# A change to a kernel

A Trainium2 kernel in Tile. Each change is traced through the code before it is run; then its result is given, and at the end why.

## The inputs

From the reference program:

~~~python
D_MODEL = 1024
BATCH = 1
SEQ = 2048
DEPTH = 1
DEC_BATCH = 8
DEC_SEQ = 8
PAST_LEN = 8192
PAGE_SIZE = 128
HEAD_DIM = 64
N_ATT_HEADS = 8
N_KV_HEADS = 4
Q_PER_KV = N_ATT_HEADS // N_KV_HEADS
D_ATT = N_ATT_HEADS * HEAD_DIM
D_KV = N_KV_HEADS * HEAD_DIM
ROT_DIM = HEAD_DIM // 4
ROPE_THETA = 500000.0
DILATED_GROUPS = ((128, 1), (512, 4), (2048, 16))
MAX_WINDOW = max(w for w, _ in DILATED_GROUPS)
ATT_BLOCK = 128
ATT_SCALE = HEAD_DIM ** -0.5
NEG_BIG = -1e30
SSM_HEAD_DIM = 64
N_SSM_HEADS = 8
D_SSM = N_SSM_HEADS * SSM_HEAD_DIM
SSM_GROUPS = 2
HEADS_PER_SSM_GROUP = N_SSM_HEADS // SSM_GROUPS
D_STATE = 128
CONV_WIDTH = 4
SSD_CHUNK = 128
D_XBC = D_SSM + 2 * SSM_GROUPS * D_STATE
D_MIX = D_ATT + D_SSM
IN_SPLITS = (D_ATT, D_ATT + D_KV, D_ATT + 2 * D_KV, D_ATT + 2 * D_KV + D_SSM,
             D_ATT + 2 * D_KV + D_SSM + D_XBC)
D_IN_PROJ = D_ATT + 2 * D_KV + D_SSM + D_XBC + N_SSM_HEADS
D_FF = 4 * D_MODEL
RMS_EPS = 1e-5
~~~

The reference program's inputs, by name, type and shape:

~~~text
x_prompt: float32 [1, 2048, 1024]
x_sample: float32 [8, 8, 1024]
cache_k: float32 [1, 8, 2048, 4, 64]
cache_v: float32 [1, 8, 2048, 4, 64]
state_conv: float32 [1, 8, 3, 1024]
state_ssm: float32 [1, 8, 8, 64, 128]
w_in: float32 [1, 1024, 2568]
w_out: float32 [1, 1024, 1024]
conv_w: float32 [1, 4, 1024]
conv_b: float32 [1, 1024]
dt_bias: float32 [1, 8]
a_log: float32 [1, 8]
d_skip: float32 [1, 8]
ssm_norm: float32 [1, 512]
norm_mix: float32 [1, 1024]
norm_mlp: float32 [1, 1024]
w_up: float32 [1, 1024, 4096]
w_down: float32 [1, 4096, 1024]
norm_final: float32 [1024]
~~~

## The kernel

This version passes the check below. Parts that the changes do not touch are left out, as marked.

~~~python
from contextlib import ExitStack
import numpy as np
import concourse.bass as bass
import concourse.bass_isa as bass_isa
import concourse.tile as tile
from concourse import mybir
F32 = mybir.dt.float32
F32R = mybir.dt.float32r
AF = mybir.ActivationFunctionType
ALU = mybir.AluOpType
AX = mybir.AxisListType
PSUM = bass.MemoryType.PSUM
DRAM = bass.MemoryType.DRAM
P = 128
D = 1024
KT = D // P
S = 2048
NB = 8
BS = 256
DB, DT = 8, 8
DS = 32
NH, NKV, HD = 8, 4, 64
NV = NKV * HD + 8
SB = 512
NSB = S // SB
NEG = -1e30
EPS = 1e-5
FF = 4096
NC = S // P
NEWP = 1280
GR = 4
XQ = 6
NBX = BS + DS
GW = 4
XG = 3
STEP = (None, 0, 2, 4, 5, 7, 8, 10, 12, 13, 15, 15, 15, 15, 15, 15)
LATE = 6
NBC = 2
HB = 4
SBF = 5
VB = 1
NBY = 2
NBZ = 2
NBE = 2
W4 = 4
SM = (0, 0, 0, 32)
NB2 = BS + max(SM)
WORK = ('', 'sb', 'ba', 'b')
LEAD = 4
COPY = 4
def plan(*legs):
    out, slot, done = [0] * 64, 0, 0
    for slots, n in legs:
        for i in range(slots):
            out[slot + i] = done + (i + 1) * n // slots
        slot, done = slot + slots, done + n
    return out[:slot] + [done] * (64 - slot)
PLAN = (plan((10, 10), (46, 48)), plan((38, 48), (18, 26)), plan((56, 48)))
OG = 3
AQ = ('xn', 'ac', 'o3', 'z', 'xz')
FUP = 2
TAIL = 4
YS = 3
MERGE = True
SQB = 1
HSB = 2
AMB = 4
WRB = 4
# ... lines 69 to 76 left out
class K:
    pass
# ... lines 79 to 87 left out
def build(nc, tc, ctx, I, O, dbg=None, stop=None):
    dbg = dbg or {}
    k = K()
    k.steps = []
    dq = lambda g: nc.scalar if g in AQ else nc.sync
    cp = ctx.enter_context(tc.tile_pool(name="const", bufs=1))
    dr = ctx.enter_context(tc.tile_pool(name="scr", bufs=1, space=DRAM))
# ... lines 95 to 101 left out
    g_mix = cp.tile([P, KT], F32, name="g_mix")
# ... lines 103 to 105 left out
    k_s = [dr.tile([NKV, HD, 2, 2, SB], F32, name=f"k_s{s}") for s in range(2)]
    qs_s = dr.tile([NH, HD, DB * DT], F32, name="qs_s")
    ks_s = dr.tile([NKV, HD, DB * DT], F32, name="ks_s")
    v3_s = dr.tile([S, 3, NKV, P], F32, name="v3_s")
    v_s, dv1_s, dv2_s = (v3_s[:, j] for j in range(3))
    xz_s = dr.tile([12, P, S], F32, name="xz_s")
    xzs_s = dr.tile([12, P, DB * DT], F32, name="xzs_s")
    o12_s = dr.tile([NKV, P, NSB, 2 * SB], F32, name="o12_s")
    o3_s = dr.tile([NKV, P, NSB * 2, 16, 32], F32, name="o3_s")
    den_s = [dr.tile([NKV, NSB, 2 * SB], F32, name=f"den_s{j}") for j in range(3)]
    p1x = ExitStack()
    wp = p1x.enter_context(tc.tile_pool(name="w", bufs=1, reuse_waits="tile", side="right"))
# ... lines 118 to 130 left out
    pn = K()
# ... lines 132 to 136 left out
    def load_w(src, pool=None, rp=None, after=None):
        if rp is None:
            raw = yp.tile([P, 4 * NBX], F32, tag="xq", name="raw", bufs=XQ)[:, :D].rearrange("p (k m) -> p k m", k=KT)
        else:
            raw = gp.tile([P, KT, P], F32, tag=rp, name="raw")
        nc.sync.dma_start(raw, src)
        pl, nb = (pool, 2) if pool else (wp, GW)
        hi = pl.tile([P, KT, P], F32R, tag="wh", name="wh", bufs=nb)
        lo = pl.tile([P, KT, P], F32R, tag="wl", name="wl", bufs=nb)
        behind(split(nc, hi, lo, raw), after)
        return hi, lo
    def mm3(ps, wh, wl, xh, xl, n, m=None):
        for kk in range(KT):
# ... lines 150 to 153 left out
            k.zl = nc.tensor.matmul(ps, wl(kk), xh(kk), start=False, stop=kk == KT - 1)
        return f
    def rstd(pool, ss, n, scale, extra=None, ps=None, o=0):
# ... lines 157 to 168 left out
        for (t0, t1, w) in [(0, 2, P)] + [(t, t + 1, w) for t, w in cut[2:]]:
            k.rc = nc.vector.tensor_scalar(rc[:w, t0:t1], ps[:w, z + t0:z + t1], scale, EPS, op0=ALU.mult, op1=ALU.add)
            nc.gpsimd.tensor_tensor(rc[:w, t0:t1], rc[:w, t0:t1], half_neg[:w].to_broadcast([w, t1 - t0]), op=ALU.pow)
# ... lines 172 to 176 left out
    g1x = ExitStack()
    gp = g1x.enter_context(tc.tile_pool(name="g1", bufs=1, reuse_waits="tile"))
    pa = g1x.enter_context(tc.tile_pool(name="pa", bufs=3, space=PSUM, reuse_waits="tile"))
    px1 = g1x.enter_context(tc.tile_pool(name="px1", bufs=1, space=PSUM, reuse_waits="tile"))
# ... lines 181 to 201 left out
    def prep_x(i):
# ... lines 203 to 206 left out
        for q in range(4):
            sq = gp.tile([P, 2 * NBX], F32, tag="sq", name="sq", bufs=SQ1).rearrange("p (a n) -> p a n", a=2)[:, :, :n]
            nc.scalar.activation(sq, xr[q], AF.Square)
            if q == 0:
                eng.tensor_tensor(ss, sq[:, 0], sq[:, 1], op=ALU.add)
            else:
                for kk in range(2):
                    eng.tensor_tensor(ss, ss, sq[:, kk], op=ALU.add)
        rs = rstd(gp, ss, n, 1.0 / D, None, px1.tile([P, 512], F32, tag="r", name="ps_r", bufs=2))
        xn_t[i] = []
        for q in range(4):
            xq = gp.tile([P, 2, 2, NBX], F32R, tag="xq", name="xq", bufs=8)[:, :, :, :n]
            for kk in range(2):
                nc.vector.scalar_tensor_tensor(xr[q][:, kk], xr[q][:, kk], g_mix[:, 2 * q + kk:2 * q + kk + 1], rs,
                                               op0=ALU.mult, op1=ALU.mult)
            k.px = split(nc, xq[:, 0], xq[:, 1], xr[q])
            dq('xn').dma_start(xn_s[i][q], xq.bitcast(F32))
            xn_t[i].append(xq)
    rawz = [gp.tile([P, 4 * NBX], F32, tag="xq", name="rawz", bufs=8)[:, :D].rearrange("p (k m) -> p k m", k=KT)
            for _ in range(4)]
    wz = [[gp.tile([P, KT, P], F32R, tag=f"z{j}", name=f"wz{j}", bufs=4) for j in range(2)] for _ in range(4)]
# ... lines 228 to 235 left out
    for m in range(2, 6):
        wq.append(load_w(I["wqk"][m], gp if m >= 4 else None, f"st{m}", k.px))
    wvh, wvl = [], []
    rawv = [gp.tile([P, 4, NBX], F32, tag="xr", name="rawv", bufs=3)[:, :, :NV] for _ in range(2)]
# ... lines 240 to 249 left out
    for i in range(NB):
# ... lines 251 to 254 left out
        if half == 0:
            for m in range(6):
                stage[m] = gp.tile([P, 2, SB], F32R, tag=f"st{m}", name=f"st{m}")
# ... lines 258 to 262 left out
        def qk_part():
            for m in range(6):
# ... lines 265 to 285 left out
                if m < 4:
                    if m == 0:
                        nc.vector.tensor_tensor(t1, t1, sw, op=ALU.add)
# ... lines 289 to 293 left out
                    if i < 2:
                        qsm = gp.tile([P, DS], F32, tag="qsm", name="qsm", bufs=2)
                        nc.scalar.activation(qsm, src[:, BS:], AF.Copy, scale=0.125)
                        if m == 0:
                            for h2 in range(2):
                                dq('qs').dma_start(qs_s[:, 8 * h2:8 * h2 + 8, ssl], qsm[64 * h2:64 * h2 + 64])
                        else:
                            dq('qs').dma_start(qs_s[:, 16 * m:16 * m + 16, ssl], qsm)
                    if half == 1:
                        sg = stage[m].bitcast(F32)
                        if m == 0:
                            for h2 in range(2):
                                dq('q').dma_start(q_s[s // 2][:, 8 * h2:8 * h2 + 8, s % 2], sg[64 * h2:64 * h2 + 64])
                        else:
                            for h in range(NH):
                                dq('q').dma_start(q_s[s // 2][h, 16 * m:16 * m + 16, s % 2], sg[16 * h:16 * h + 16])
                else:
                    kf = gp.tile([P, NBX], F32, tag="kf", name="kf", bufs=2)[:, :n]
                    j = m - 4
                    if m == 4:
                        for r0 in (0, 64):
                            nc.vector.tensor_tensor(kf[r0:r0 + 32], t1[r0:r0 + 32], sw[r0:r0 + 32], op=ALU.add)
# ... lines 316 to 321 left out
                    dq('kT').dma_start(O["kT"][j, :, i * BS:(i + 1) * BS], kf[:, :BS])
                    if i < 2:
                        ks = kf[:, BS:]
                        if m == 4:
                            for h2 in range(2):
                                dq('qs').dma_start(ks_s[:, 8 * h2:8 * h2 + 8, ssl], ks[64 * h2:64 * h2 + 32])
                                dq('qs').dma_start(ks_s[2 * h2:2 * h2 + 2, 16:32, ssl], ks[64 * h2 + 32:64 * h2 + 64])
                        else:
                            dq('qs').dma_start(ks_s[:, 32:64, ssl], ks)
                    if half == 1:
                        sg = stage[m].bitcast(F32)
                        if m == 4:
                            for h2 in range(2):
                                for g in range(NKV):
                                    r0 = 64 * h2 + 8 * g
                                    dq('k').dma_start(k_s[s // 2][g, 8 * h2:8 * h2 + 8, s % 2], sg[r0:r0 + 8])
                                for e in range(2):
                                    r0 = 64 * h2 + 32 + 16 * e
                                    dq('k').dma_start(k_s[s // 2][2 * h2 + e, 16:32, s % 2], sg[r0:r0 + 16])
                        else:
                            for g in range(NKV):
                                dq('k').dma_start(k_s[s // 2][g, 32:64, s % 2], sg[32 * g:32 * g + 32])
        def v_part():
# ... lines 345 to 347 left out
            for (o, p0, mrows, c) in tiles:
# ... lines 349 to 351 left out
                for kk in range(KT):
# ... lines 353 to 355 left out
                    nc.tensor.matmul(ps, xl, wvh[kk // 2][:, kk % 2], start=False, stop=kk == KT - 1)
# ... lines 357 to 359 left out
                if c == NC:
                    dq('vs').dma_start(O["vnew"][pv], vf[:, :NV - 8])
                    continue
                rows = slice(c * P, (c + 1) * P)
                v4 = vf[:, :NV - 8].rearrange("p (g d) -> p g d", g=NKV)
                dq('vO').dma_start(O["v"][rows], vf[:, :NV - 8])
                v_t[c] = v4
                vhl = gp.tile([P, 3, NKV, 2, HD], F32R, tag="vhl", name="vhl", bufs=2)
                nj = 1 + (c >= 1) + (c >= 4)
                for j, back in enumerate((0, 1, 4)[:nj]):
                    src = v4
                    if back:
                        src = gp.tile([P, NKV, HD], F32, tag="dv", name="dv", bufs=2)
                        nc.gpsimd.tensor_tensor(src, v_t[c - back], v4, op=ALU.subtract)
                    split(nc, vhl[:, j, :, 0], vhl[:, j, :, 1], src)
                dq('v3').dma_start(v3_s[rows, :nj].rearrange("t j g d -> t j (g d)"),
                                  vhl[:, :nj].rearrange("p j g h d -> p j (g h d)").bitcast(F32))
        def z_part(i):
            n, xn = nblk(i), xn_t.pop(i)
            for m in range(4):
# ... lines 380 to 385 left out
                dq('z').dma_start(xz_s[8 + m, :, i * BS:(i + 1) * BS], ev[:, :BS])
                if i < 2:
                    dq('z').dma_start(xzs_s[8 + m, :, i * DS:(i + 1) * DS], ev[:, BS:])
# ... lines 389 to 396 left out
    room = [[gp.tile([P, 4, NBX], F32, tag="xr", name="small", bufs=3).rearrange("p k n -> p (k n)"), 0] for _ in range(2)]
# ... lines 398 to 403 left out
    ac_s = dr.tile([NC, 8, P], F32, name="ac_s")
    acs_s = dr.tile([8, 64], F32, name="acs_s")
    dtb = gp.tile([P, 8], F32, name="dtb")
    behind(nc.sync.dma_start(dtb, I["dtb"].to_broadcast([P, 8])), k.gate)
    Aneg = gp.tile([P, 8], F32, name="Aneg")
    behind(nc.sync.dma_start(Aneg, I["alog"].to_broadcast([P, 8])), k.gate)
# ... lines 410 to 424 left out
    nc.vector.tensor_tensor(x_, dt_all, dtb[:, None, :].to_broadcast([P, NC + 1, 8]), op=ALU.add)
# ... lines 426 to 429 left out
    nc.vector.tensor_scalar(w_, e_, 2.0, None, op0=ALU.add)
    nc.vector.reciprocal(w_, w_)
# ... lines 432 to 436 left out
    for n in (15, 13, 11, 9, 7, 5, 3):
        nc.vector.scalar_tensor_tensor(fl(q_), fl(q_), 1.0 / n, fl(t_), op0=ALU.add, op1=ALU.mult)
    nc.vector.scalar_tensor_tensor(fl(q_), fl(q_), 1.0, fl(w_), op0=ALU.add, op1=ALU.mult)
    nc.vector.tensor_scalar(x_, x_, 0.0, None, op0=ALU.max)
    nc.vector.scalar_tensor_tensor(fl(dtv), fl(q_), 2.0, fl(x_), op0=ALU.mult, op1=ALU.add)
    dA = small([P, NC + 1, 8])
    nc.vector.tensor_tensor(dA, dtv, Aneg[:, None, :].to_broadcast([P, NC + 1, 8]), op=ALU.mult)
# ... lines 444 to 460 left out
    nc.vector.tensor_tensor(dAm, dA[:64, NC][:, None, :].to_broadcast([64, DB, 8]),
                            bmask[:, :, None].to_broadcast([64, DB, 8]), op=ALU.mult)
# ... lines 463 to 474 left out
    dq('ac').dma_start(ac_s.rearrange("c h t -> (c h) t"), acT)
# ... lines 476 to 479 left out
    dq('ac').dma_start(acs_s, acTs)
    g1x.close()
    yp = p1x.enter_context(tc.tile_pool(name="g2", bufs=1, reuse_waits="tile", side="right"))
    pg = p1x.enter_context(tc.tile_pool(name="pg", bufs=2, space=PSUM, reuse_waits="tile", side="right"))
    if stop == "g1":
        p1x.close()
# ... lines 486 to 489 left out
    hp = ctx.enter_context(tc.tile_pool(name="hst", bufs=1))
    atx = ExitStack()
    at = atx.enter_context(tc.tile_pool(name="at", bufs=1, reuse_waits="tile"))
    atqx = ExitStack()
    atq = atqx.enter_context(tc.tile_pool(name="atq", bufs=1, reuse_waits="tile"))
    pb = atx.enter_context(tc.tile_pool(name="pb", bufs=2, space=PSUM, reuse_waits="tile"))
    m1 = at.tile([P, SB], mybir.dt.uint8, name="m1")
    m2 = at.tile([P, SB], mybir.dt.uint8, name="m2")
    m3 = at.tile([P, 2 * NSB, 1, 32], F32, name="m3")
# ... lines 499 to 506 left out
    nc.vector.tensor_copy(rows_r[:, 0:96], zeros[:, 0:96])
    nc.vector.tensor_copy(rows_r[:, 96:128], ones_r.bitcast(F32)[:, 0:32])
    nc.vector.tensor_copy(rows_r[:, 128:224], zeros[:, 0:96])
    def bank1(ps):
        return ps.rearrange("p (h z b) -> p h z b", h=2, z=16)
    def bank2(ps):
        return ps.rearrange("p (h m r b) -> p h m r b", h=2, m=4, r=2)
    def bank3(ps):
        return ps.rearrange("p (a z b) -> p a z b", a=8, z=2)
    def flat(a):
        return a.rearrange("p h z b -> p (h z b)")
    def half3(a, zh):
        return a.rearrange("p (h z b) -> p h (z b)", h=2, z=16)[:, :, 256 * zh:256 * zh + 256]
    def chunk1(a, c):
        return a[:, :, :, 8 * c:8 * c + 8]
    def chunk2(a, r):
        return a.rearrange("p h (m r) b -> p h m r b", r=4)[:, :, :, r]
    def pair2(a, half):
        return a.rearrange("p h (m r) b -> p (h m) (r b)", r=4)[:, :, 64 * half:64 * half + 64]
    class G:
        pass
    qt = atq.tile([P, NSB, 2, 16, 32], F32R, name="qt")
    kA = atq.tile([P, S], F32R, name="kA")
    kB = atq.tile([P, S], F32R, name="kB")
    def att_load(g, G_=None, parts=(0, 1)):
        if G_ is None:
            G_ = G()
            G_.qt, G_.kA, G_.kB = qt, kA, kB
        for sj in parts:
            ss = slice(2 * sj, 2 * sj + 2)
            for hl in range(2):
                sl = slice(64 * hl, 64 * hl + 64)
                for h_, kt in enumerate((kA, kB)):
                    nc.sync.dma_start(kt[sl, 2 * sj * SB:2 * (sj + 1) * SB].rearrange("p (s c) -> p s c", s=2).bitcast(F32),
                                      k_s[sj][g, :, :, h_])
                for j in range(2):
                    nc.sync.dma_start(qt[sl, ss, j].rearrange("p s z b -> p s (z b)").bitcast(F32), q_s[sj][2 * g + j, :, :, hl])
        return G_
    def qk(G_, ps, items):
        first = True
        for (ksl, mv, ov) in items:
            for kt in (G_.kA, G_.kB):
                k.mm = nc.tensor.matmul(ov, kt[:, ksl], mv, start=first, stop=False, skip_group_check=True)
                first = False
    def att_qk3(G_):
        G_.S3 = [at.tile([P, NSB, 2, 8, 32], F32, tag="S3", name="S3", bufs=4) for _ in range(2)]
        G_.S3v = [t.rearrange("p s h z b -> p (s h) z b") for t in G_.S3]
        q3 = G_.qt.rearrange("p s h z b -> p (s h) z b")
        for z0 in range(0, 16, 2):
            ps = pb.tile([P, 512], F32, tag="qk", name="ps_qk3", bufs=3)
            qk(G_, ps, [(slice(z0 + e, S, 16), q3[:, :, z0 + e], bank3(ps)[:, :, e]) for e in range(2)])
            nc.vector.tensor_tensor(G_.S3v[z0 // 8][:, :, z0 % 8:z0 % 8 + 2], bank3(ps),
                                    m3.to_broadcast([P, 2 * NSB, 2, 32]), op=ALU.add)
    def att_a(G_, g, s):
        T = G()
        T.g, T.s = g, s
        rows = slice(s * SB, (s + 1) * SB)
        qv = G_.qt[:, s]
        T.A = []
# ... lines 566 to 606 left out
        T.V1 = at.tile([P, 4, P], F32R, tag="V1", name="V1", bufs=VB)
        T.V2 = at.tile([P, 4, P], F32R, tag="V2", name="V2", bufs=VB)
        T.dV1 = at.tile([P, 4, P], F32R, tag="dV1", name="dV1", bufs=VB)
        T.dV2 = at.tile([P, 4, P], F32R, tag="dV2", name="dV2", bufs=VB)
# ... lines 611 to 622 left out
        T.M = at.tile([P, 2 * SB], F32, tag="w4", name="M", bufs=W4)
        nc.vector.tensor_tensor(T.M, flat(T.A[0]), flat(T.A[1]), op=ALU.max)
# ... lines 625 to 637 left out
    def att_b(G_, T):
        g, s = T.g, T.s
        psd = pb.tile([P, 512], F32, tag="den", name="ps_den", bufs=1)
        for n, A in enumerate(T.A):
# ... lines 642 to 649 left out
        for grp, A in enumerate(T.A):
            V, dV = (T.V1, T.dV1) if grp == 0 else (T.V2, T.dV2)
            for half in range(2):
# ... lines 653 to 688 left out
                else:
                    ov = pair2(O12, half)
                    nc.vector.tensor_tensor(ov, ov, ps.rearrange("p (a b) -> p a b", a=8), op=ALU.add)
        dq('o12L' if g == 3 and s == 3 else 'o12').dma_start(o12_s[g, :, s], flat(O12))
        den = den_out(psd)
        q = dq('denL' if g == 3 and s == 3 else 'den')
        q.dma_start(den_s[0][g, s].rearrange("(x f b) -> f x b", f=2, b=16), den[0:64:32].rearrange("f (x b) -> f x b", b=16))
        q.dma_start(den_s[1][g, s].rearrange("(x f b) -> f x b", f=2, b=64), den[64:128:32].rearrange("f (x b) -> f x b", b=64))
    def att_c(G_, g):
        for z0 in range(0, 16, 4):
# ... lines 699 to 717 left out
            dq('o3L' if g == 3 else 'o3').dma_start(o3_s[g, :, :, z0:z0 + 4], O3)
            if z0 % 8 == 4:
                den = den_out(psd)
                nc.sync.dma_start(den_s[2][g].rearrange("s (h c f b) -> c f (s h) b", h=2, c=2, f=4)[z0 // 8],
# ... lines 722 to 731 left out
    def g2(grp, ws, i, xn, step):
        n = nblk(i)
        for m in range(grp, grp + GR):
# ... lines 735 to 738 left out
            if m == grp and step is not None:
                behind(f, k.steps[step])
            ev = yp.tile([P, NBX], F32, tag="ev", name="ev", bufs=2)[:, :n]
            nc.scalar.activation(ev, ps, AF.Copy)
            dq('xz').dma_start(xz_s[m, :, i * BS:(i + 1) * BS], ev[:, :BS])
            if i < 2:
                dq('xz').dma_start(xzs_s[m, :, i * DS:(i + 1) * DS], ev[:, BS:])
            yield
    def cload(nm, shape):
        t = cp.tile(shape, F32, name=nm)
        behind(nc.sync.dma_start(t, I[nm]), k.gate)
        return t
    convw = cload("convw", [P, 8, 4])
    convb = cload("convb", [P, 8])
    dskip = cload("dskip", [P, 4])
    normw = cload("normw", [P, 4])
    g_mlp = cload("g_mlp", [P, KT])
    g_fin = cload("g_fin", [P, KT])
    for t in (convw, convb, normw):
        nc.vector.tensor_scalar(t, t, 0.5, None, op0=ALU.mult)
    G_ = att_load(0, None, (0,))
    ws0 = [load_w(I["wxz"][m]) for m in range(GR)]
    xq0 = load_xn(0)
    att_load(0, G_, (1,))
    T = att_a(G_, 0, 0)
    for step in range(NKV * NSB):
        g, s = divmod(step, NSB)
        Gn, Tn = G_, None
        if step + 1 < NKV * NSB:
            g1, s1 = divmod(step + 1, NSB)
            if s1 == 0:
                Gn = att_load(g1)
            Tn = att_a(Gn, g1, s1)
        att_b(G_, T)
        if s == NSB - 1:
            att_c(G_, g)
        G_, T = Gn, Tn
    for i in range(NB):
        for _ in g2(0, ws0, i, load_xn(i) if i else xq0, STEP[i]):
            pass
    ws4 = [load_w(I["wxz"][m]) for m in range(4, 8)]
    def xbc(lo, hi):
        for i in range(lo, hi):
            yield from g2(4, ws4, i, load_xn(i), STEP[8 + i])
    for _ in xbc(0, 8 - LATE):
        pass
# ... lines 785 to 790 stand in the diff
        for nm, t in (("o12_s", o12_s), ("o3_s", o3_s), ("xzs_s", xzs_s)):
            if nm in dbg:
                nc.sync.dma_start(dbg[nm], t)
        return
    c2 = ctx.enter_context(tc.tile_pool(name="c2", bufs=1, reuse_waits="tile"))
    pm = ctx.enter_context(tc.tile_pool(name="pm", bufs=3, space=PSUM, reuse_waits="tile"))
    pd = ctx.enter_context(tc.tile_pool(name="pd", bufs=2, space=PSUM, reuse_waits="tile"))
    k.rot = 0
    def psm(name):
        return pm.tile([P, 512], F32, tag="m", name=name)
    def psd(name):
        return pd.tile([P, 512], F32, tag="pd", name=name)
    smx = [c2.tile([P, KT, DB * DT], F32R, name=f"smx{j}") for j in range(2)]
    r_s = dr.tile([NKV, NSB, 2 * SB], F32, name="r_s")
    h_s = [dr.tile([KT, P, 2, NB2], F32, name=f"h_s{T}") for T in range(4)]
    sp = ctx.enter_context(tc.tile_pool(name="ssd", bufs=1, reuse_waits="tile"))
    w0 = ctx.enter_context(tc.tile_pool(name="w0", bufs=1, reuse_waits="tile"))
    k.wi = 0
    def load_wm(src):
        def ring(tag, name, n, dt):
            pl, nb = (w0, W0) if k.wi % n < W0 else (mp, n - W0)
            return pl.tile([P, 4, P], dt, tag=tag, name=name, bufs=nb)
        raw = ring("raw", "raw_m", WRB, F32)
        k.wd = nc.sync.dma_start(raw, src)
        hi = ring("wh", "wm_h", WHB, F32R)
        lo = ring("wl", "wm_l", WHB, F32R)
        k.at["ACT"] = nc.scalar.activation(hi, raw, AF.Copy)
        nc.vector.tensor_tensor(lo, raw, hi.bitcast(F32), op=ALU.subtract)
# ... lines 819 to 839 stand in the diff
        lo_t = 0 if c else 3
        if c == 0:
            nc.vector.memset(xc[:, :, 0:3], 0.0)
        nc.sync.dma_start(xc[:, :, lo_t:], xz_s[0:8].rearrange("m p t -> p m t")[:, :, c * P - 3 + lo_t:(c + 1) * P])
        ar = te.tile([P, 8, P], F32, tag="ar", name="ar", bufs=nb)
        nc.sync.dma_start(ar, ac_s[c:c + 1].to_broadcast([P, 8, P]))
        L.xc, L.ar = xc, ar
        def late():
            L.zt = te.tile([P, 4, P], F32, tag="zt", name="zt", bufs=NBZ if nb > 1 else 1)
            nc.sync.dma_start(L.zt, xz_s[8:12].rearrange("m p t -> p m t")[:, :, c * P:(c + 1) * P])
            L.ea = te.tile([P, 4, P], F32, tag="ea", name="ea", bufs=NBE if nb > 1 else 1)
            yield
            for e in range(2):
                nc.sync.dma_start(L.ea[64 * e:64 * e + 64], ac_s[c:c + 1, e::2].to_broadcast([64, 4, P]))
            yield
        L.late = late()
        if nb > 1:
# ... lines 857 to 862 stand in the diff
        cv = te.tile([P, 8, P], F32, tag="cv", name="cv", bufs=nb)
        nc.gpsimd.affine_select(ar, ar, pattern=[[0, 8], [1, P]], compare_op=ALU.is_ge, fill=NEG, base=0,
                                channel_multiplier=-1)
        for m in range(8):
            nc.scalar.activation(cv[:, m], xc[:, m, 3:], AF.Identity, scale=convw[:, m, 3:4], bias=convb[:, m:m + 1])
            for tap in range(3):
                nc.vector.scalar_tensor_tensor(cv[:, m], xc[:, m, tap:tap + P], convw[:, m, tap:tap + 1], cv[:, m],
                                               op0=ALU.mult, op1=ALU.add)
            if m % 2:
                next(L.late, None)
                yield
                for h in range(m - 1, m + 1):
                    nc.scalar.activation(ar[:, h], ar[:, h], AF.Exp, bias=nacum[:, c, h:h + 1])
        zt, ea = L.zt, L.ea
        nc.scalar.activation(ea, ea, AF.Exp)
        th = xc.rearrange("p m t -> p (m t)")[:, :8 * P]
        nc.scalar.activation(th, f1(cv), AF.Tanh)
        nc.vector.scalar_tensor_tensor(f1(cv), th, 1.0, f1(cv), op0=ALU.add, op1=ALU.mult)
        nc.scalar.activation(y, zt, AF.Tanh, scale=0.5)
        nc.vector.scalar_tensor_tensor(f1(zt), f1(y), 1.0, f1(zt), op0=ALU.add, op1=ALU.mult)
        yield
        px = psm("ps_xt")
        for m in range(4):
            nc.tensor.transpose(px[:, m * P:(m + 1) * P], cv[:, m], ident)
        x8 = px.rearrange("p (h d) -> p h d", h=8)
        xdt = tx.tile([P, 8, HD], F32, tag="xdt", name="xdt", bufs=nb)
        xw = tx.tile([P, 8, HD], F32, tag="xw", name="xw", bufs=nb)
        nc.vector.tensor_tensor(xdt, x8, dtv[:, c, :, None].to_broadcast([P, 8, HD]), op=ALU.mult)
        nc.vector.tensor_tensor(xw, x8, wend[:, c, :, None].to_broadcast([P, 8, HD]), op=ALU.mult)
# ... lines 892 to 896 left out
        bt = tx.tile([P, 2, P], F32, tag="bt", name="bt", bufs=nb)
        nc.scalar.activation(bt, pbt[:, :256].rearrange("p (g n) -> p g n", g=2), AF.Copy)
        yield
        cb = pbt[:, 256:].rearrange("p (g n) -> p g n", g=2)
        for g in range(2):
            nc.vector.tensor_tensor(ar[:, 4 * g:4 * g + 4], ar[:, 4 * g:4 * g + 4],
                                    cb[:, g:g + 1].to_broadcast([P, 4, P]), op=ALU.mult)
        py = psm("ps_y")
        for h in range(8):
            nc.tensor.matmul(py[64 * (h % 2):64 * (h % 2) + 64, (h // 2) * P:(h // 2) * P + P], xdt[:, h], ar[:, h],
                             start=True, stop=True, skip_group_check=True)
        py4 = py.rearrange("p (m t) -> p m t", m=4)
        if st.h is not None:
            po = psm("ps_yo")
            for m in range(4):
                nc.tensor.matmul(po[:, m * P:(m + 1) * P], st.h[:, m * P:(m + 1) * P], cv[:, 6 + m // 2],
                                 start=True, stop=True, skip_group_check=True)
            nc.vector.tensor_tensor(ea, po.rearrange("p (m t) -> p m t", m=4), ea, op=ALU.mult)
            nc.vector.tensor_tensor(y, py4, ea, op=ALU.add)
# ... lines 916 to 922 left out
        if st.h is not None:
            nc.gpsimd.tensor_tensor(hn.rearrange("p (h d) -> p h d", h=8), st.h.rearrange("p (h d) -> p h d", h=8),
                                    cdec[:, c, :, None].to_broadcast([P, 8, HD]), op=ALU.mult)
            nc.vector.tensor_tensor(hn, hn, pst, op=ALU.add)
        else:
            nc.scalar.activation(hn, pst, AF.Copy)
        st.h = hn
        yield
        for m in range(4):
            nc.vector.scalar_tensor_tensor(y[:, m], cv[:, m], dskip[:, m:m + 1], y[:, m], op0=ALU.mult, op1=ALU.add)
        nc.gpsimd.tensor_tensor(y, y, zt, op=ALU.mult)
        yield
        sq = tx.tile([P, 4, P], F32, tag="xw", name="sq2", bufs=nb)
        nc.scalar.activation(sq, y, AF.Square)
        nc.gpsimd.tensor_tensor(sq[:, 0::2], sq[:, 0::2], sq[:, 1::2], op=ALU.add)
        pr_ = psm("ps_ss")
        rc = tx.tile([P, 2], F32, tag="rc", name="rc_s", bufs=nb)
        dg = tx.tile([P, 2, P], F32, tag="rb", name="dg_s", bufs=nb)
        for g in range(2):
            nc.tensor.matmul(pr_[:, 508 + g:509 + g], sq[:, 2 * g], ones[:, 0:1], start=True, stop=True, skip_group_check=True)
        nc.vector.tensor_scalar(rc, pr_[:, 508:510], 1.0 / 1024, EPS, op0=ALU.mult, op1=ALU.add)
        nc.gpsimd.tensor_tensor(rc, rc, half_neg.to_broadcast([P, 2]), op=ALU.pow)
        for g in range(2):
            nc.scalar.activation(dg[:, g], ident, AF.Copy, scale=rc[:, g:g + 1])
        nc.tensor.matmul(pr_[:, :256], ones, f1(dg), start=True, stop=True, skip_group_check=True)
# ... lines 948 to 951 left out
        split(nc, mix[0][:, 4:, a, o:o + P], mix[1][:, 4:, a, o:o + P], y)
        yield
    def merge_load(s, i, nc, tx):
        pr, j = divmod(i, 2)
        parts = []
        rd = tx.tile([P, SB], F32, tag="rd", name="rd")
        def loads():
            for src in (o12_s, o3_s):
                for part in range(2):
                    t = tx.tile([P, SB], F32, tag="am", name="am", bufs=4)
# ... lines 962 to 968 left out
                    yield
            for e in range(2):
                nc.sync.dma_start(rd[64 * e:64 * e + 64],
                                  r_s[2 * pr + e:2 * pr + e + 1, s, j * SB:(j + 1) * SB].to_broadcast([64, SB]))
            yield
        return parts, rd, loads()
    def merge(i, L, mix, nc):
        v3 = lambda t: t.rearrange("p (z b) -> p z b", z=16)
        parts, rd, _ = L
        nc.gpsimd.tensor_tensor(parts[2], parts[2], parts[3], op=ALU.add)
        nc.vector.tensor_tensor(parts[0], parts[0], parts[1], op=ALU.add)
        yield
        an = parts[1]
        nc.vector.tensor_tensor(parts[0], parts[0], parts[2], op=ALU.add)
        nc.vector.tensor_tensor(an.rearrange("p (b z) -> p z b", z=16), v3(parts[0]), v3(rd), op=ALU.mult)
        split(nc, mix[0][:, i, :, :BS], mix[1][:, i, :, :BS], an.rearrange("p (a n) -> p a n", a=2))
        yield
    def mixsmp(T, mix):
        for a in range(2):
            s0 = 2 * sum(SM[:T]) + a * SM[T]
# ... lines 989 to 1000 stand in the diff
            c = 4 * T + j
            M = merge_load(T, j, nc, tx)
            for p, _ in enumerate(ssd(c, L, mix, nc, tx, te, nb)):
                if p == 6 and j < 3:
                    L = ssd_load(c + 1, nc, te, nb)
                elif p > 0:
                    next(M[2], None)
                yield
            for _ in M[2]:
                pass
            yield from merge(j, M, mix, nc)
        own.close()
    def work(T, mix):
        for part in WORK[T]:
            if part == "b":
                yield from branch(T, mix, pn)
            elif part == "s":
                yield from sample_ssm(nc, tc, I, O, psm, ident, ones, E)
            else:
                yield from sample_att(nc, tc, I, O, psm, ident, qs_s, ks_s, smx, kn_s)
        if SM[T]:
            mixsmp(T, mix)
    def mm(ps, wh, wl, xh, xl, nk=4, first=True, last=True, after=None):
        for kk in range(nk):
            behind(nc.tensor.matmul(ps, wh[:, kk], xh(kk), start=first and kk == 0, stop=False), after)
            after = None
            nc.tensor.matmul(ps, wh[:, kk], xl(kk), start=False, stop=False)
            r = nc.tensor.matmul(ps, wl[:, kk], xh(kk), start=False, stop=last and kk == nk - 1)
        return r
    mix = mixtiles()
# ... lines 1031 to 1037 stand in the diff
        pass
    for m in range(8):
        dq('cp').dma_start(O["convp"][:, m], xz_s[m, :, S - 3:])
    wout0 = [load_wm(I["wout"][0, :, 4 * h:4 * h + 4]) for h in range(2)] if W0 else None
    cx.close()
    p1x.close()
    if stop == "smp":
        return
    mp = ctx.enter_context(tc.tile_pool(name="mlp", bufs=1, reuse_waits="tile"))
    pa = ctx.enter_context(tc.tile_pool(name="pm3", bufs=3, space=PSUM, reuse_waits="tile"))
    class Q:
        pass
    class Cols:
        def __init__(c, n, a=None):
            c.n, c.a, c.w = n, a, 2 * BS if a is None else n
        def __call__(c, t):
            return t[:, :, :c.n] if c.a is None else t[:, c.a, :c.n]
        def bank(c, ps):
            return ps.rearrange("p (a n) -> p a n", a=2) if c.a is None else ps[:, :c.n]
    def pair(tag, name, bufs, dt=F32):
        return mp.tile([P, 2, NB2], dt, tag=tag, name=name, bufs=bufs)
    def out(T, mix):
        n = BS + SM[T]
        X = Q()
        X.T, X.n = T, n
        X.cols = [Cols(n, a) for a in range(2)] if SM[T] or not MERGE else [Cols(n)]
        X.xh = [pair("xh", "xh_m", 8, F32R) for _ in range(KT)]
        X.xl = [pair("xl", "xl_m", 8, F32R) for _ in range(KT)]
        ss = pair("ss", "ss_m", 1)
        for m in range(KT):
# ... lines 1068 to 1072 left out
            for c in X.cols:
                ps = c.bank(pa.tile([P, 512], F32, tag="pa", name="ps_o"))
                for h in range(2):
                    mm(ps, w[h][0], w[h][1], lambda kk: c(mix[0][:, 4 * h + kk]), lambda kk: c(mix[1][:, 4 * h + kk]),
                       first=h == 0, last=h == 1, after=k.zl if T == m == h == 0 else None)
                h_ = c(t)
                nc.vector.tensor_tensor(h_, h_, ps, op=ALU.add)
# ... lines 1080 to 1084 left out
            dq('h').dma_start(h_s[T][m, :, :, :n], t[:, :, :n])
        X.rs = pair("rs", "rs", 1)
        for c in X.cols:
            nc.scalar.activation(c(X.rs), norm(c, ss), AF.Copy)
# ... lines 1089 to 1095 left out
    def sumsq(c, ss, h, m, eng=None):
# ... lines 1097 to 1101 left out
        (eng or nc.gpsimd).tensor_tensor(c(ss), c(ss), c(sq), op=ALU.add)
    def load_acc(X, T):
        X.acc = []
        for m in range(KT):
# ... lines 1106 to 1108 left out
    def up(X, f):
# ... lines 1110 to 1113 left out
        for c in X.cols:
# ... lines 1115 to 1119 left out
            nc.vector.scalar_tensor_tensor(r, ps, 0.0, c(X.rs), op0=ALU.max, op1=ALU.mult)
# ... lines 1121 to 1124 left out
    def down_w(X, w, us, m, c):
# ... lines 1126 to 1130 left out
        k.at["DVE"] = nc.vector.tensor_tensor(h, h, ps, op=ALU.add)
        return h
    def down(X, ch, us, tick):
        for m in range(KT):
# ... lines 1135 to 1142 left out
    def scale(X, m, c, rs):
        y = c(X.acc[m])
        return nc.vector.scalar_tensor_tensor(y, y, g_fin[:, m:m + 1], rs, op0=ALU.mult, op1=ALU.mult)
    def final(X, T):
        n = X.n
        for c in X.cols:
            rs = norm(c, X.sf)
            for m in range(KT):
                scale(X, m, c, rs)
                if c is X.cols[-1]:
                    dq('y').dma_start(O["yT"][T, m, :, :, :n], X.acc[m][:, :, :n])
    def finish(X, us):
# ... lines 1155 to 1158 left out
        def tail(a):
            c = X.cols[a]
            rs = norm(c, X.sf, sq)
            def one(m):
                d = scale(X, m, c, rs)
# ... lines 1164 to 1166 left out
            todo.extend((one, m) for m in range(KT))
        def step(m, a):
            c = X.cols[a]
            h = down_w(X, ws[m], us, m, c)
            if m == KT - 1:
# ... lines 1172 to 1175 left out
        for m in range(KT - TAIL):
            ws[m] = load_wm(I["wdn"][7, m])
            for a in range(2):
                step(m, a)
        for m in range(KT - TAIL, KT):
            ws[m] = load_wm(I["wdn"][7, m])
            step(m, 0)
        for m in range(KT - TAIL, KT):
            step(m, 1)
            if m == KT - TAIL:
# ... lines 1186 to 1195 left out
    X = out(0, mix)
    us = [up(X, f) for f in range(4)]
    k.slot = 0
    for T in range(4):
        load_acc(X, T)
        gen = None
        if T < 3:
            nmix = mixtiles()
# ... lines 1204 to 1214 left out
        for ch in range(8):
# ... lines 1216 to 1218 left out
            elif T < 3:
                for _ in gen:
# ... lines 1221 to 1223 left out
            if T == 3 and ch == 7:
                for _ in range(8):
# ... lines 1226 to 1232 left out
        if T < 3:
# ... lines 1234 to 1236 left out
            X = Xn
    nc.sync.dma_start(O["ssmp"], st.h)
def sample_ssm(nc, tc, I, O, psm, ident, ones, E):
# ... lines 1240 to 1242 left out
    NT = DB * DT
    ld = E["ld"]
    with ExitStack() as cx:
        sp = cx.enter_context(tc.tile_pool(name="smp1", bufs=1, reuse_waits="tile"))
        mix = sp.tile([P, 4, NT], F32, name="mix")
        xc = sp.tile([P, 8, DB, DT + 3], F32, name="xc_s")
        cv = sp.tile([P, 8, DB, DT], F32, name="cv_s")
        c3 = [sp.tile([P, 8, DB, 3], F32, name=f"c3{j}") for j in range(2)]
# ... lines 1251 to 1253 left out
        nc.vector.tensor_copy(m3_(xc)[:, :, 3:], m3_(cv))
        nc.vector.tensor_copy(m3_(xc)[:, :, 0:3], m3_(c3[0]))
        nc.vector.tensor_copy(m3_(c3[1]), m3_(cv)[:, :, DT - 3:])
        nc.sync.dma_start(O["convs"], c3[1])
        for m in range(8):
            nc.vector.tensor_scalar(cv[:, m], xc[:, m, :, 3:], convw[:, m, 3:4], convb[:, m:m + 1], op0=ALU.mult, op1=ALU.add)
            for tap in range(3):
                nc.vector.scalar_tensor_tensor(cv[:, m], xc[:, m, :, tap:tap + DT], convw[:, m, tap:tap + 1], cv[:, m],
                                               op0=ALU.mult, op1=ALU.add)
        th = sp.tile([P, 8, DB, DT], F32, name="th_s")
        nc.scalar.activation(th, cv, AF.Tanh)
        f2 = lambda t: t.rearrange("p m b t -> p (m b t)")
        nc.vector.scalar_tensor_tensor(f2(cv), f2(th), 1.0, f2(cv), op0=ALU.add, op1=ALU.mult)
        cf = cv.rearrange("p m b t -> p m (b t)")
        zt = sp.tile([P, 4, NT], F32, name="zt_s")
        ld(nc.sync.dma_start(zt, xzs_s[8:12].rearrange("m p t -> p m t")))
        tz = f2(th)[:, :4 * NT]
        f3 = lambda t: t.rearrange("p m t -> p (m t)")
        nc.scalar.activation(tz, f3(zt), AF.Tanh, scale=0.5)
        nc.vector.scalar_tensor_tensor(f3(zt), tz, 1.0, f3(zt), op0=ALU.add, op1=ALU.mult)
# ... lines 1274 to 1276 left out
        xdt = sp.tile([NT, 8, HD], F32, name="xdt_s")
        xw = sp.tile([NT, 8, HD], F32, tag="xw_s", name="xw_s")
        x8 = px[:NT].rearrange("p (h d) -> p h d", h=8)
        nc.vector.tensor_tensor(xdt, x8, dtv[:NT, NC, :, None].to_broadcast([NT, 8, HD]), op=ALU.mult)
        nc.vector.tensor_tensor(xw, x8, wend[:NT, NC, :, None].to_broadcast([NT, 8, HD]), op=ALU.mult)
# ... lines 1282 to 1286 left out
        bt = sp.tile([NT, 2, P], F32, name="bt_s")
        nc.scalar.activation(bt, pbt[:NT, :256].rearrange("p (g n) -> p g n", g=2), AF.Copy)
        ar = sp.tile([NT, 8, NT], F32, name="ar_s")
        ld(nc.sync.dma_start(ar, acs_s[None].to_broadcast([NT, 8, NT])))
        sm = sp.tile([NT, NT], F32, name="smk")
        ld(nc.sync.dma_start(sm, I["smk"]))
        nc.vector.tensor_tensor(ar, ar, sm[:, None, :].to_broadcast([NT, 8, NT]), op=ALU.add)
        for h in range(8):
            nc.scalar.activation(ar[:, h], ar[:, h], AF.Exp, bias=nacum[:NT, NC, h:h + 1])
        for g in range(2):
            nc.vector.tensor_tensor(ar[:, 4 * g:4 * g + 4], ar[:, 4 * g:4 * g + 4],
                                    pbt[:NT, None, 256 + g * NT:256 + (g + 1) * NT].to_broadcast([NT, 4, NT]), op=ALU.mult)
        cm = sp.tile([P, 2, DB * (NT + DT)], F32, name="cm")
# ... lines 1300 to 1302 left out
        yield
        po = psm("ps_yos")
        for b in range(DB):
            h0 = sp.tile([P, 512], F32, tag="h0", name="h0", bufs=3)
# ... lines 1307 to 1310 left out
            bm = sp.tile([NT, 2, P], F32, tag="bm", name="bm", bufs=2)
# ... lines 1312 to 1316 left out
            hn = sp.tile([P, 512], F32, tag="h0", name="hn_s", bufs=3)
            nc.gpsimd.tensor_tensor(hn.rearrange("p (h d) -> p h d", h=8), h0.rearrange("p (h d) -> p h d", h=8),
                                    decs[:, b, :, None].to_broadcast([P, 8, HD]), op=ALU.mult)
            nc.vector.tensor_tensor(hn, hn, pst, op=ALU.add)
            nc.sync.dma_start(O["ssms"][:, b], hn)
            yield
        yo = sp.tile([NT, 8, HD], F32, tag="xw_s", name="yo")
        nc.vector.tensor_tensor(yo, po[:NT].rearrange("p (h d) -> p h d", h=8), ea_s[:, :, None].to_broadcast([NT, 8, HD]), op=ALU.mult)
        yo_f = yo.rearrange("p h d -> p (h d)")
        py = psm("ps_ys")
# ... lines 1327 to 1329 left out
        for h in range(8):
            nc.tensor.matmul(py[64 * (h % 2):64 * (h % 2) + 64, (h // 2) * NT:(h // 2) * NT + NT], xdt[:, h], ar[:, h],
                             start=False, stop=False, skip_group_check=True)
        y = sp.tile([P, 4, NT], F32, name="y_s")
        for m in range(4):
            nc.vector.scalar_tensor_tensor(y[:, m], cf[:, m], dskip[:, m:m + 1], py[:, m * NT:(m + 1) * NT], op0=ALU.mult, op1=ALU.add)
        nc.vector.tensor_tensor(y, y, zt, op=ALU.mult)
        sq = sp.tile([P, 4, NT], F32, name="sq_s")
        nc.scalar.activation(sq, y, AF.Square)
        nc.vector.tensor_tensor(sq[:, 0::2], sq[:, 0::2], sq[:, 1::2], op=ALU.add)
        pr_ = psm("ps_sss")
        rc = sp.tile([NT, 2], F32, name="rc_p")
        dg = sp.tile([NT, 2, NT], F32, name="dg_p")
        for g in range(2):
            nc.tensor.matmul(pr_[:NT, 508 + g:509 + g], sq[:, 2 * g], ones[:, 0:1], start=True, stop=True, skip_group_check=True)
        nc.vector.tensor_scalar(rc, pr_[:NT, 508:510], 1.0 / 1024, EPS, op0=ALU.mult, op1=ALU.add)
        nc.gpsimd.tensor_tensor(rc, rc, half_neg[:NT].to_broadcast([NT, 2]), op=ALU.pow)
# ... lines 1347 to 1350 left out
        for m in range(4):
            nc.vector.scalar_tensor_tensor(mix[:, m], y[:, m], normw[:, m:m + 1], rb[:, m // 2], op0=ALU.mult, op1=ALU.mult)
        split(nc, smx[0][:, 4:], smx[1][:, 4:], mix)
        yield
def sample_att(nc, tc, I, O, psm, ident, qs_s, ks_s, smx, kn_s):
    NT = DB * DT
    with ExitStack() as cx:
        sp = cx.enter_context(tc.tile_pool(name="smp", bufs=1, reuse_waits="tile"))
        mix = sp.tile([P, 4, NT], F32, name="mixA")
        qz = sp.tile([P, 2, DB, 2, 2, DT], F32, name="qz")
        nc.vector.memset(qz, 0.0)
        kn = sp.tile([P, 2, NT], F32, name="kn")
        qr = sp.tile([P, 256], F32, tag="ao", name="qr", bufs=1).rearrange("p (a j n) -> p a j n", a=2, j=2)
# ... lines 1364 to 1370 left out
        sk = sp.tile([P, NEWP + DT], F32, name="sk")
        nc.sync.dma_start(sk, I["sk"])
        pk = psm("ps_kn")
        kr = sp.tile([P, 256], F32, tag="ao", name="kr", bufs=1).rearrange("p (a d) -> p a d", a=2)[:NT]
# ... lines 1375 to 1380 left out
        yield
        mixa = mix.rearrange("p (a j) n -> p a j n", a=2)
        for bp in range(DB // 2):
            Sx = sp.tile([P, NEWP + DT], F32, tag="Sx", name="Sx", bufs=1)
            V = []
            for be in range(2):
                b = 2 * bp + be
                vn = sp.tile([DT, 256], F32, tag="vn", name="vn", bufs=2)
# ... lines 1389 to 1391 left out
                for n0 in range(0, NEWP + DT, 512):
# ... lines 1393 to 1395 left out
                    for pr in range(2):
                        kt = sp.tile([P, 512], F32, tag="kts", name="kts", bufs=3)
# ... lines 1398 to 1404 left out
                    nc.vector.tensor_tensor(Sx[r0:r0 + 64, n0:n1], ps[r0:r0 + 64, :n1 - n0], sk[r0:r0 + 64, n0:n1], op=ALU.add)
                yield
            mx = sp.tile([P, 1], F32, tag="mx", name="mx", bufs=1)
            nc.vector.tensor_reduce(mx, Sx, axis=AX.X, op=ALU.max, negate=True)
            nc.scalar.activation(Sx, Sx, AF.Exp, bias=mx)
            dn = sp.tile([P, 1], F32, tag="dn", name="dn", bufs=2)
            nc.vector.tensor_reduce(dn, Sx, axis=AX.X, op=ALU.add)
            nc.vector.reciprocal(dn, dn)
            NK = NEWP // P
            PT = []
            for q0 in range(0, NK + 1, 4):
                q1 = min(q0 + 4, NK + 1)
                ps = psm("ps_pt")
                pt_ = sp.tile([P, q1 - q0, P], F32, tag="PT", name="PT", bufs=3)
# ... lines 1419 to 1426 left out
            yield
            po = psm("ps_po")
            for be in range(2):
                o = po[64 * be:64 * be + 64, :256]
                for j in range(5):
                    v = sp.tile([P, 2, 256], F32, tag="vts", name="vts", bufs=2)
# ... lines 1433 to 1437 left out
                yield
            ao = sp.tile([P, 256], F32, tag="ao", name="ao", bufs=1)
# ... lines 1440 to 1448 left out
            yield
        split(nc, smx[0][:, :4], smx[1][:, :4], mix)
# ... lines 1451 to 1462 left out
def masks():
# ... lines 1464 to 1472 left out
    m3 = np.repeat(m3, 2, axis=1).reshape(P, 2 * NSB, 1, 32).astype(np.float32)
# ... lines 1474 to 1493 left out
def mtiles(w, cols):
    w = w[:, cols]
    return np.ascontiguousarray(w.reshape(KT, P, -1, P).transpose(2, 1, 0, 3))
# ... lines 1497 to 1504 left out
def prep(x):
    x = {n: np.asarray(a) for n, a in x.items()}
    A = {}
    xpT = x["x_prompt"][0].T.reshape(KT, P, S)
    xsT = x["x_sample"].reshape(DB * DT, D).T.reshape(KT, P, DB * DT)
    xb = np.zeros((KT, P, NB, NBX), np.float32)
    xb[:, :, :, :BS] = xpT.reshape(KT, P, NB, BS)
    xb[:, :, :2, BS:] = xsT.reshape(KT, P, 2, DS)
# ... lines 1513 to 1541 left out
    xr = np.zeros((KT, P, 8, NB2), np.float32)
    xr[:, :, :, :BS] = xpT.reshape(KT, P, 8, BS)
    for T in range(4):
# ... lines 1545 to 1547 left out
    A["xres"] = xr.reshape(KT, P, 4, 2, NB2).transpose(2, 0, 1, 3, 4)
# ... lines 1549 to 1551 left out
    A["wdn"] = x["w_down"][0].reshape(8, 4, P, KT, P).transpose(0, 3, 2, 1, 4)
    A["tabq"] = rope_tables()
    return {n: np.ascontiguousarray(a) for n, a in A.items()}
OUTS = {
    "kT": (2, P, S), "v": (S, 256), "vnew": (DB * DT, 256), "yT": (4, KT, P, 2, NB2), "convp": (P, 8, 3),
    "ssmp": (P, 512), "ks": (DB, 2048, 256), "vs": (DB, 2048, 256), "convs": (P, 8, DB, 3), "ssms": (P, DB, 512),
}
def post(r):
    f = lambda a: np.ascontiguousarray(a, dtype=np.float32)
    yT = r["yT"].transpose(0, 3, 4, 1, 2).reshape(8, NB2, D)
# ... lines 1562 to 1566 left out
    sp = r["ssmp"].T.reshape(1, 1, 8, 64, P)
    cs = r["convs"].transpose(2, 3, 1, 0).reshape(1, DB, 3, 1024)
    ss = r["ssms"].transpose(1, 2, 0).reshape(1, DB, 8, 64, P)
    return (f(yp.reshape(1, S, D)), f(ys.reshape(DB, DT, D)), f(k.reshape(1, 1, S, 4, 64)),
            f(r["v"].reshape(1, 1, S, 4, 64)), f(cp), f(sp), f(r["ks"].reshape(1, DB, 2048, 4, 64)),
            f(r["vs"].reshape(1, DB, 2048, 4, 64)), f(cs), f(ss))
def kernel(**inputs):
# ... lines 1574 to 1579 left out
    with tile.TileContext(nc, schedule_with_timeline_sim=True) as tc:
        with ExitStack() as ctx:
# ... lines 1582 to 1584 left out
~~~

## The check

Each version is built for the chip and then run in the instruction-level simulator with its race detector on. The run must end, and the outputs must be finite and agree with the reference within bounds. A version can fail by a data race, a semaphore race, a deadlock, NaN or inf, wrong values, a read of memory that it has not written, or a refusal by the build. The simulator fills memory that was never written with NaN and refuses most reads of bytes that still belong to an earlier tile. Tile gives a tile its slot at its first write; tiles of one tag take their slots in the order in which the code first writes them, while other ready work may be reordered; a deadlock over slots is found when the kernel is built.

## Change 1, to the kernel above

~~~diff
--- before.py
+++ after.py
@@ -785,6 +785,7 @@
     atqx.close()
     atx.close()
     te0 = p1x.enter_context(tc.tile_pool(name="te0", bufs=1, reuse_waits="tile", side="right"))
+    te0.tile([P, 4, P], F32, tag="y", name="y", bufs=NBY)
     tx0 = p1x.enter_context(tc.tile_pool(name="tx0", bufs=1, reuse_waits="tile", side="right"))
     if stop == "at":
         p1x.close()
@@ -819,21 +820,6 @@
         k.at["SP"] = k.wd
         k.wi += 1
         return hi, lo
-    cx = ExitStack()
-    tp = cx.enter_context(tc.tile_pool(name="dtp", bufs=1, reuse_waits="tile"))
-    dens = [tp.tile([P, P], F32, name=f"dent{j}") for j in range(3)]
-    for t, d in zip(dens, den_s):
-        nc.sync.dma_start(t, d.rearrange("g s (a b) -> (g s a) b", b=P))
-    dent = dens[0]
-    for t in dens[1:]:
-        nc.vector.tensor_tensor(dent, dent, t, op=ALU.add)
-    nc.vector.reciprocal(dent, dent)
-    dq('rs').dma_start(r_s.rearrange("g s (a b) -> (g s a) b", b=P), dent)
-    st = K()
-    st.h = None
-    def mixtiles():
-        return [sp.tile([P, KT, 2, NB2], F32R, tag=f"mix{j}", name=f"mix{j}") for j in range(2)]
-    f1 = lambda t: t.rearrange("p m t -> p (m t)")
     def ssd_load(c, nc, te, nb):
         L = K()
         xc = te.tile([P, 8, P + 3], F32, tag="xc", name="xc", bufs=nb)
@@ -857,6 +843,22 @@
             for _ in L.late:
                 pass
         return L
+    L0 = ssd_load(0, nc, te0, NBC)
+    cx = ExitStack()
+    tp = cx.enter_context(tc.tile_pool(name="dtp", bufs=1, reuse_waits="tile"))
+    dens = [tp.tile([P, P], F32, name=f"dent{j}") for j in range(3)]
+    for t, d in zip(dens, den_s):
+        nc.sync.dma_start(t, d.rearrange("g s (a b) -> (g s a) b", b=P))
+    dent = dens[0]
+    for t in dens[1:]:
+        nc.vector.tensor_tensor(dent, dent, t, op=ALU.add)
+    nc.vector.reciprocal(dent, dent)
+    dq('rs').dma_start(r_s.rearrange("g s (a b) -> (g s a) b", b=P), dent)
+    st = K()
+    st.h = None
+    def mixtiles():
+        return [sp.tile([P, KT, 2, NB2], F32R, tag=f"mix{j}", name=f"mix{j}") for j in range(2)]
+    f1 = lambda t: t.rearrange("p m t -> p (m t)")
     def ssd(c, L, mix, nc, tx, te, nb):
         xc, ar = L.xc, L.ar
         y = te.tile([P, 4, P], F32, tag="y", name="y", bufs=NBY if nb > 1 else 1)
@@ -989,12 +991,12 @@
             sl = slice(s0, s0 + SM[T])
             for j in range(2):
                 nc.scalar.activation(mix[j][:, :, a, BS:BS + SM[T]], smx[j][:, :, sl], AF.Copy)
-    def branch(T, mix, nc, nb=1, tx=None, te=None):
+    def branch(T, mix, nc, nb=1, tx=None, te=None, L=None):
         own = ExitStack()
         if tx is None:
             tx = own.enter_context(tc.tile_pool(name="tx", bufs=1, reuse_waits="tile"))
         te = te or tx
-        L = ssd_load(4 * T, nc, te, nb)
+        L = L or ssd_load(4 * T, nc, te, nb)
         for _ in range(LEAD):
             yield
         for j in range(4):
@@ -1031,7 +1033,7 @@
     E = dict(dtv=dtv, ea_s=ea_s, nacum=nacum, wend=wend, decs=decs, bmask=bmask, convw=convw, convb=convb, dskip=dskip,
              normw=normw, half_neg=half_neg, dr=dr, xzs_s=xzs_s, acs_s=acs_s, qs_s=qs_s, ks_s=ks_s, smx=smx, ld=lambda d: behind(d, k.og))
     fill = xbc(8 - LATE, 8)
-    for i, _ in enumerate(branch(0, mix, nc, NBC, tx0, te0)):
+    for i, _ in enumerate(branch(0, mix, nc, NBC, tx0, te0, L0)):
         if i % 2 or i < 4:
             next(fill, None)
     for _ in fill:
~~~

### Trace

1. The hunks in order.
 - Hunk 1: a bare `te0.tile([P, 4, P], F32, tag="y", name="y", bufs=NBY)` directly after `te0` opens; no handle is kept.
 - Hunk 2: removes the `dtp` pool, the `dens` loads, the reciprocal, the `r_s` store, `st`, `mixtiles` and `f1` from in front of `ssd_load`.
 - Hunk 3: adds `L0 = ssd_load(0, nc, te0, NBC)` after `ssd_load`, then restores the removed block unchanged. Tags touched: `xc`, `ar`, `zt`, `ea` of `te0`; DRAM `xz_s`, `ac_s`.
 - Hunk 4: `branch` gains `L=None` and uses `L = L or ssd_load(4 * T, nc, te, nb)`.
 - Hunk 5: passes `L0` to `branch(0, mix, nc, NBC, tx0, te0, L0)`.

2. Does the bare tile use up one of the two `y` slots? A tile takes its slot at its first write, and no instruction writes this one. In `ssd`, `y = te.tile([P, 4, P], F32, tag="y", ... bufs=NBY if nb > 1 else 1)` has the same shape, dtype and bufs (NBC = 2, so NBY = 2). Chunk 0's `y` takes one slot at the Tanh write, chunk 1's the other, and chunks 2 and 3 wait for releases of written tiles. The bare tile has no accessors, so none of these waits names it.

3. Does the tag cost extra space? It is 4·128·4 = 2048 bytes per partition, times 2, and `ssd` already declares exactly that under the same tag in the same pool. The maximum per tag is unchanged; at most the place of `y` among the tags moves.

4. Are all the names used by the early `ssd_load` bound? It reads `te`, `nb`, `c`, `nc`, `xz_s`, `ac_s`, `NBZ`, `NBE` and `K`. `xz_s` and `ac_s` come from the first phase. `st`, `f1` and `mixtiles`, now defined after the call, are read only in `ssd`, in `mix = mixtiles()` and later, which all run after the restored block. No unbound name.

5. Is the data written before chunk 0 reads it? With c = 0, `lo_t` = 3; the memset fills `xc` columns 0..2 and the DMA brings `xz_s[0:8]` columns 0..127 into columns 3..130. Rows 0–3 for i = 0 were stored by `g2(0, ws0, ...)`, rows 4–7 by `xbc(0, 8 - LATE)` = `xbc(0, 2)`, which is exhausted above the new call. Rows 8–11 come from `z_part`, and `ac_s` from `dq('ac').dma_start(...)`. All precede it in program order, so Tile records read-after-write edges. The Trainium skill's DMA page says that DMAs through one engine are not ordered without the completion semaphore; here Tile generates that wait from those recorded accesses.

6. Does the late half still happen? nb = 2, so `if nb > 1:` runs `for _ in L.late: pass`, loading `zt` and both 64-partition halves of `ea`. `next(L.late, None)` in `ssd` then meets an exhausted generator, as it did when `branch` made the load.

7. Is chunk 0 loaded twice, exhausting the ring? `L0` is a plain `K` object and truthy, so `L or` skips the second call. The `xc` sequence is chunk 0 (slot one), chunk 1 at p == 6 of j = 0 (slot two), chunk 2 at p == 6 of j = 1 after all use of chunk 0, and none at j = 3. The order of first writes for every tag is 0, 1, 2, 3, as before. `work` calls `branch(T, mix, pn)` with L None and loads its own.

8. Could the earlier loads close a cycle with `fill` or `dens`? `fill = xbc(2, 8)` writes `xz_s` rows 4–7 from column 512 on; chunk 0 reads columns 0..127, earlier in program order, so any edge points forward. The `dens` loads may sit behind L0's on SP, but L0 depends only on earlier stores, on released attention memory and on the DVE memset; none needs `dent` or `r_s`.

9. Does moving `dens` drop a wait? The loads, adds, reciprocal and store are identical and still precede `merge_load`'s read of `r_s`. The `dtp` pool opens after `w0` and `cx.close()` still follows the branch; `te0` is on the other side, so stack order holds. The new VectorE neighbour, the `xc` memset, has no input and shares no tile with the adds.

10. Weighing: the riskiest access is the early read of `xz_s`, closed by `for _ in xbc(0, 8 - LATE):` running first. What remains is how the builder handles a tile with no accessor, which the Trainium skill does not say; by the slot rule it holds nothing. The forecast is a pass.

Verdict before the run: it passes the check (chance of passing: 86 in 100).

### Result

The version passed the check. It also gave the right result on a Trainium2 chip.

## Why change 1 passed

A near version produced NaN or inf:

~~~text
NonfiniteError: xz_s_83 has 131072 nan elements, 100%
~~~

From that version to this one (the hunks that bear on the fault; 4 others are left out):

~~~diff
--- before.py
+++ after.py
@@ -793,8 +770,4 @@
                 Gn = att_load(g1)
             Tn = att_a(Gn, g1, s1)
-            if step + 2 == NKV * NSB:
-                atqx.close()
-                te0 = p1x.enter_context(tc.tile_pool(name="te0", bufs=1, reuse_waits="tile", side="right"))
-                L0 = ssd_load(0, nc, te0, NBC)
         att_b(G_, T)
         if s == NSB - 1:
@@ -845,4 +821,28 @@
         k.wi += 1
         return hi, lo
+    def ssd_load(c, nc, te, nb):
+        L = K()
+        xc = te.tile([P, 8, P + 3], F32, tag="xc", name="xc", bufs=nb)
+        lo_t = 0 if c else 3
+        if c == 0:
+            nc.vector.memset(xc[:, :, 0:3], 0.0)
+        nc.sync.dma_start(xc[:, :, lo_t:], xz_s[0:8].rearrange("m p t -> p m t")[:, :, c * P - 3 + lo_t:(c + 1) * P])
+        ar = te.tile([P, 8, P], F32, tag="ar", name="ar", bufs=nb)
+        nc.sync.dma_start(ar, ac_s[c:c + 1].to_broadcast([P, 8, P]))
+        L.xc, L.ar = xc, ar
+        def late():
+            L.zt = te.tile([P, 4, P], F32, tag="zt", name="zt", bufs=NBZ if nb > 1 else 1)
+            nc.sync.dma_start(L.zt, xz_s[8:12].rearrange("m p t -> p m t")[:, :, c * P:(c + 1) * P])
+            L.ea = te.tile([P, 4, P], F32, tag="ea", name="ea", bufs=NBE if nb > 1 else 1)
+            yield
+            for e in range(2):
+                nc.sync.dma_start(L.ea[64 * e:64 * e + 64], ac_s[c:c + 1, e::2].to_broadcast([64, 4, P]))
+            yield
+        L.late = late()
+        if nb > 1:
+            for _ in L.late:
+                pass
+        return L
+    L0 = ssd_load(0, nc, te0, NBC)
     cx = ExitStack()
     tp = cx.enter_context(tc.tile_pool(name="dtp", bufs=1, reuse_waits="tile"))
~~~

The place where this could most easily have broken is the position of `L0 = ssd_load(0, nc, te0, NBC)`. For c = 0 it reads `xz_s[0:8]`, columns 0 to 127. Those rows are stored only by `g2`: rows 0–3 by `g2(0, ws0, i, ...)`, rows 4–7 by `xbc`. In the passing version the call follows both that loop and `for _ in xbc(0, 8 - LATE): pass`, so each row has its i = 0 store earlier in program order, and Tile can record the read-after-write dependency.

The near version made the same call inside the attention loop, under `if step + 2 == NKV * NSB:`, before any `g2` had been issued. The message says `xz_s_83 has 131072 nan elements, 100%`. The load covers 8 rows × 128 partitions × 128 columns = 131072 elements, exactly that count, all unwritten. No dependency could order the read behind a store that the code had not yet issued.

The deciding rule comes from the code and the message: a load issued before its producer in program order reads what was there, and never-written DRAM is NaN. The bare `te0.tile(...)` of `y` has no write, so it took no slot that caused trouble in this run.

The trace in hindsight. Step 5 decided it: it named the writers of rows 0–3, 4–7 and 8–11 and placed them before the new call; `xbc(0, 2)` recounts right, since 8 − LATE = 2. Recounted: `y` is 4·128·4 = 2048 bytes, `fill` starts at column 2·256 = 512, and the chunk 0 load ends at column 127. Step 5's claim for rows 8–11 rests on where `z_part` is called, which is left out. Step 8's released attention memory is likewise not fully printed. The pass settles the open doubt of step 10: the accessor-free tile is accepted by the builder and brings no deadlock here; a pass alone does not show that it delays nothing.

To carry over. When a prefetch of a DRAM scratch tensor is hoisted, check for each row and column it reads that the storing loop has already been issued in program order, because Tile orders a read only behind writes that come before it.
